# A change to a kernel

A Trainium2 kernel in raw Bass. Each change is traced through the code before it is run; then its result is given, and at the end why.

## The inputs

From the reference program:

~~~python
D_MODEL = 1024
BATCH = 1
SEQ = 256
DEPTH = 1
PLE_DIM = 256
HEAD_DIM = 64
A_Q_HEADS = 8
A_KV_HEADS = 2
A_GROUP = A_Q_HEADS // A_KV_HEADS
A_WINDOW = 128
B_HEADS = 8
B_PATTERNS = ((128, 1), (512, 4), (2048, 16))
N_HEADS_TOTAL = A_Q_HEADS + B_HEADS
A_Q = A_Q_HEADS * HEAD_DIM
A_KV = A_KV_HEADS * HEAD_DIM
B_W = B_HEADS * HEAD_DIM
D_IN = A_Q + 2 * A_KV + 3 * B_W
D_MIX = A_Q + B_W
D_FF = 2816
NUM_BUCKETS = 32
MAX_DISTANCE = 2048
BLOCK = 128
EPS = 1e-6
NEG_INF = -1e30
DEPTH_2 = 2
CTX_LEN = 256
GRID_W = 64
N_HEADS = 8
N_KV_HEADS = 2
KV_GROUP = N_HEADS // N_KV_HEADS
HEAD_DIM_2 = 128
ATTN_WIDTH = N_HEADS * HEAD_DIM_2
KV_WIDTH = N_KV_HEADS * HEAD_DIM_2
ROPE_AXIS_DIM = HEAD_DIM_2 // 2
ROPE_THETA = 10000.0
Q_BLOCK = 128
HYENA_WIDTH = D_MODEL // 2
HYENA_PROJ = 3 * HYENA_WIDTH
SHORT_CONV = 3
FILTER_EMB = 33
FILTER_BANDS = (FILTER_EMB - 1) // 2
FILTER_HIDDEN = 64
FILTER_OUT_GAIN = 0.05
DECAY_TARGET = 1e-2
FAST_DECAY_PCT = 0.3
SLOW_DECAY_PCT = 1.5
def setup_inputs(seed=0):
    out = dict(first_inputs(seed))
    for name, value in second_inputs(seed + 1).items():
        if name != "x":
            out[name + "_2"] = value
    return out
def setup_inputs(seed=0):
    import zlib
    import numpy as np
    out = dict(_drawn_inputs(seed))
    spreads = {}
    factors = {'sinks': 8.0,
     'ffn2_post_g': 3.675,
     'ple_pre_g': 4.846,
     'ctx_2': 3.844,
     'b_mod_2': 4.042,
     'q_norm_2': 8.0,
     'k_norm_2': 8.0,
     'conv_b_2': 8.0,
     'filt_freq_2': 3.848}
    for name, (base, spread) in spreads.items():
        noise = np.random.default_rng([zlib.crc32(name.encode()), seed]).standard_normal(out[name].shape)
        drawn = base * np.exp(spread * noise) if base else spread * noise
        out[name] = jnp.asarray(drawn.astype(out[name].dtype))
    for name, factor in factors.items():
        out[name] = (out[name] * factor).astype(out[name].dtype)
    return out
~~~

## The kernel

This version passes the check below. Parts that the changes do not touch are left out, as marked.

~~~python
from contextlib import ExitStack
import numpy as np
import concourse.bass as bass
from concourse import mybir
F32 = mybir.dt.float32
F32R = mybir.dt.float32r
ALU = mybir.AluOpType
ACT = mybir.ActivationFunctionType
AX = mybir.AxisListType
P = 128
D = 1024
KT = D // P
# ... lines 13 to 96 left out
    at, used = {}, []
# ... lines 98 to 104 left out
PAR_AT, PAR_USED = param_rows()
# ... lines 106 to 117 left out
def lin(i, step, const):
    return const if i is None else i * step + const
# ... lines 120 to 133 left out
def two_blocks_kernel(nc, d):
    with ExitStack() as ctx:
        sems = {}
        def S(name):
            if name not in sems:
                sems[name] = ctx.enter_context(nc.semaphore(name))
            return sems[name]
        K = 1024
        slab = 207 * K + 768
        nc.alloc_sbuf_tensor("slab", [P, slab // 4], F32)
        base = nc.sbuf_base - slab
        def at(name, shape, off, dt=F32):
            assert off + 4 * int(np.prod(shape[1:])) <= slab, name
            return nc.alloc_sbuf_tensor_at(name, shape, dt, offset=base + off)
        X = at("X", [P, KT, TB], 0)
        RAW = at("RAW", [P, RING, CH], 16 * K)
        WHI = at("WHI", [P, RING, CH], 40 * K, F32R)
        WLO = at("WLO", [P, RING, CH], 64 * K, F32R)
        AHI1, ALO1 = at("AHI1", [P, KT, TX], 88 * K, F32R), at("ALO1", [P, KT, TX], 104 * K, F32R)
        AHI2, ALO2 = at("AHI2", [P, KT, TB], 88 * K, F32R), at("ALO2", [P, KT, TB], 104 * K, F32R)
        BIAS = [at("BIAS0", [P, 8, TX], 96 * K), at("BIAS1", [P, 8, TX], 112 * K)]
        SHI1, SLO1 = at("SHI1", [P, RING, 2, TX], 120 * K, F32R), at("SLO1", [P, RING, 2, TX], 132 * K, F32R)
        SHI2, SLO2 = at("SHI2", [P, RING, 2, TB], 120 * K, F32R), at("SLO2", [P, RING, 2, TB], 132 * K, F32R)
        REL, ONEHOT = at("REL", [NBKT, 16], 126 * K), at("ONEHOT", [NBKT, 384], 127 * K)
        MASK, EXT = at("MASK", [16, 384], 138 * K), at("EXT", [16, 384], 140 * K)
        PHI, PLO = at("PHI", [P, 2, TX], 130 * K, F32R), at("PLO", [P, 2, TX], 142 * K, F32R)
        DFT = at("DFT", [P, 2, 2, TB], 120 * K)
        IDFT = at("IDFT", [P, CTILES, TX], 128 * K)
        KR = at("KR", [P, 2, 2, TX], 132 * K)
        KIZ = at("KIZ", [P, 2, 2, TX], 136 * K)
        KRX = at("KRX", [P, 2, TX], 140 * K)
        ROT = at("ROT", [P, P], 142 * K)
        HHI, HLO = at("HHI", [P, HT, TB], 120 * K, F32R), at("HLO", [P, HT, TB], 132 * K, F32R)
        A = 144 * K
        XS, CS, PST = at("XS", [P, 2, D], A), at("CS", [P, 2, D], A + 8 * K), at("PST", [P, 2, TX], A + 16 * K)
        GS = at("GS", [P, 4, P], A + 18 * K)
        HB1, HB2 = at("HB1", [P, FT, TX], A), at("HB2", [P, FT, TB], A)
        MRAW, MLO = at("MRAW", [P, RING, CH // 2], A + 24 * K), at("MLO", [P, RING, CH // 2], A + 24 * K, F32R)
        MHI = at("MHI", [P, RING, CH // 2], A + 36 * K, F32R)
        MROW = at("MROW", [4, 2 * P], 129 * K)
        SQ1, SQ2 = at("SQ1", [P, KT, TX], A), at("SQ2", [P, KT, TB], A)
        FB, TU = at("FB", [P, KT, TX], A + 8 * K), at("TU", [P, KT, TX], A + 16 * K)
        PG = at("PG", [P, KT, TX], A + 16 * K)
        Z = at("Z", [P, 18, TX], A)
        VT1 = at("VT1", [P, 10, P], A + 18 * K)
        KS = at("KS", [P, TX], A + 23 * K)
        SB1 = [at(f"SB1{i}", [P, 4, TX], A + (24 + 6 * i) * K) for i in range(2)]
        SB0 = [at(f"SB0{i}", [P, 4, P], A + (28 + 6 * i) * K) for i in range(2)]
        PT1 = [at(f"PT1{i}", [P, 4, 3 * P], A + (36 + 6 * i) * K) for i in range(2)]
        QKV = at("QKV", [P, 12, TB], A)
        VT2 = at("VT2", [P, 8, P], A + 24 * K)
        HSQ = at("HSQ", [P, 2, TB], 192 * K)
        PB = at("PB", [P, 2, 2, TB], A + 32 * K)
        PT2 = at("PT2", [P, 2, 4, TX], A + 40 * K)
        BR = at("BR", [P, 2, TX], 196 * K)
        ROPE = at("ROPE", [P, 2, TX], 198 * K)
        FW4, DEC = at("FW4", [FH, 2 * HW], A + 36 * K), at("DEC", [P, 2, HW], A + 32 * K)
        HF = at("HF", [P, 2, 2, HW], A + 40 * K)
        ZF = at("ZF", [FE, TX], 192 * K)
        FW = [at(f"FW{i}", [FE if i == 0 else FH, FH], 193 * K + 256 * i) for i in range(3)]
        FU = at("FU", [FH, 4, TX], A + 24 * K)
        HA = at("HA", [FH, 3, TX], A + 28 * K)
        HY = at("HY", [P, 12, TB], A + 24 * K)
        YS = at("YS", [P, 2, CTILES, TX], A + 32 * K)
        VTT = at("VTT", [P, 2, HW], 124 * K)
        A2HI, A2LO = at("A2HI", [P, KT, TB], A + 16 * K, F32R), at("A2LO", [P, KT, TB], A + 32 * K, F32R)
        MG = at("MG", [P, KT, TB], A)
        YF, OUTS = at("YF", [P, KT, TX], A + 16 * K), at("OUTS", [P, 2, D], A + 24 * K)
        GU = at("GU", [P, RING, 2, TX], 192 * K)
        SIL = at("SIL", [P, RING, TB], 192 * K)
        SG = at("SG", [P, 2, 2, TB], 192 * K)
        YT1, YT2 = at("YT1", [P, 2, 2, TX], 192 * K), at("YT2", [P, 2, 2, TX], 196 * K)
        P32 = at("P32", [P, 2, TX], 198 * K)
        RT = at("RT", [P, TB], 200 * K)
        PAR = at("PAR", [P, 4, P], 202 * K)
        IDENT, ONES = at("IDENT", [P, P], 204 * K), at("ONES", [P, P], 204 * K + 512)
        small = [205 * K]
        def sm(name, shape):
            t = at(name, shape, small[0])
            small[0] += (4 * int(np.prod(shape[1:])) + 31) // 32 * 32
            return t
        MOD = sm("MOD", [P, 2, 48, 2])
        GM = sm("GM", [P, 2, 2, 8, 2])
        HG = sm("HG", [P, 2, 8])
        SC = sm("SC", [P, 8, 2])
        SCR = at("SCR", [P, 8, 4], small[0], F32R)
        small[0] += 128
        MSUM = sm("MSUM", [P, 48, 4])
        STD, RC = sm("STD", [P, 40]), sm("RC", [P, 40])
        NM, SMX, RS = sm("NM", [P, 2, 8]), sm("SMX", [P, 2, 8]), sm("RS", [P, 2, 8])
        SINK, SE = sm("SINK", [P, 2, 8]), sm("SE", [P, 2, 8])
        EPSC = sm("EPSC", [P, 2])
        PS = ctx.enter_context(nc.psum_tensor("PS", [P, 8, 512], F32))
        bias_rows = nc.dram_tensor("bias_rows", (16, 384), F32).ap()
        def par(name, first=0, n=1):
            g, row, rows = PAR_AT[name]
            return PAR[:, g, row + first:row + first + n]
        def over_tokens(ap, n):
            return ap.unsqueeze(2).broadcast_to([P, ap.shape[1], n])
        def over_tiles(ap, n):
            return ap.unsqueeze(1).broadcast_to([P, n, ap.shape[1]])
        def ring1(j):
            return PS[:, 4 + j % 3, :].rearrange("p (t n) -> p t n", t=2)
        def projected(b):
            return PS[:, (5, 6, 7, 4)[b], :].rearrange("p (t n) -> p t n", t=2)
        def ringp(j):
            return PS[:, j % 3, :].rearrange("p (t n) -> p t n", t=2)
        def ring2(j, n):
            s = 2 * (j % 3)
            return PS[:, s:s + 2, :] if n == TB else PS[:, s, :].rearrange("p (t n) -> p t n", t=2)
        def acc(m, n):
            return PS[:, m, :] if n == TB else PS[:, m // 2, m % 2 * TX:m % 2 * TX + TX]
        def stat_row(n_norm, t):
            return PS[:, STAT_BANK[n_norm], 0:P * t]
        def load_rows(eng, name):
            g, row, rows = PAR_AT[name]
            src = d[name]
            dims = " ".join("abc"[:len(src.shape)])
            flat = src.rearrange(f"{dims} -> ({dims})") if len(src.shape) > 1 else src
            width = FH if g == 3 else P
            eng.dma_start(GS[row:row + rows, g, 0:width], flat.rearrange("(r n) -> r n", n=width)).then_inc(S(f"in_par{g}"), 16)
        block = ctx.enter_context(nc.Block())
        @block.sync
        def _(sp):
            def load(i, c, src, dst, half=lambda ap, t: ap[:, t * (ap.shape[1] // 2):(t + 1) * (ap.shape[1] // 2), :]):
                if c >= RING:
                    sp.wait_ge(S("lo_done"), lin(i, 3, c - RING + 1))
                for t in range(2):
                    sp.dma_start(half(dst(RAW[:, c % RING, :]), t), half(src, t)).then_inc(S(f"raw{c % RING}"), 16)
            def cols(w, n_first, k=KT, width=2 * P):
                return w.rearrange("(k p) n -> p k n", p=P)[:, :, bass.ds(n_first, width)]
            def by_k(k):
                return lambda r: r.rearrange("p (k n) -> p k n", k=k)
            def mod_load(layer, i, half):
                if half < 0:
                    return
                t = 2 * MODC * layer + half
                if t >= RING:
                    if half == 0:
                        sp.wait_ge(S("act_lo"), 3 * KT)
                    sp.wait_ge(S("mod_used"), lin(i, 6, t - RING + 1))
                k = 4 * (half % 2)
                src = cols(d["w_mod_2"][layer], lin(i, 3 * 2 * P, half // 2 * 2 * P))[:, k:k + 4, :]
                sp.dma_start(MRAW[:, t % RING, :].rearrange("p (k n) -> p k n", k=4), src)\
                  .then_inc(S(f"mod_raw{t % RING}"), 16)
            def gate_up(stage, w, layer=None):
                view = w.rearrange("(k p) (t n) -> p k t n", p=P, t=2)
                def body(i, j, c):
                    if c == 1:
# ... lines 283 to 285 left out
                    if layer == 0 and i is None and j == 1:
                        sp.dma_start(PST[:, :, :], d["p"][0, 0].rearrange("(t p) n -> p t n", p=P)).then_inc(S("in_p"), 16)
                        sp.dma_start(CS[:, :, :], d["ctx_2"][0].rearrange("(t p) n -> p t n", p=P)).then_inc(S("in_ctx"), 16)
                    if layer is not None:
# ... lines 290 to 292 left out
            def down(stage, w, layer=None):
                view = w.rearrange("(k p) n -> p k n", p=P)
                def body(i, j, c):
                    load(i, c, view[:, bass.ds(lin(i, 6, 2 * j), 2), :], by_k(2))
                    if layer is not None and i is None and j < 3:
# ... lines 298 to 315 left out
            sp.dma_start(IDENT[:, :], d["ident"]).then_inc(S("in_ident"), 16)
# ... lines 317 to 353 left out
        def _(pool):
# ... lines 355 to 400 left out
            for layer in range(2):
                ctx_over_rms(2 * layer)
                pool.wait_ge(S(f"tables{layer}"), 160)
                for r, j in enumerate((8, 0, 2, 4, 6)):
                    pool.wait_ge(S("h_rot"), 5 * layer + r + 1)
                    pool.tensor_tensor(QKV[:, j:j + 2, 0:TX], QKV[:, j:j + 2, 0:TX], over_tiles(ROPE[:, 0, :], 2), ALU.mult)\
# ... lines 407 to 410 left out
        def _(act):
# ... lines 412 to 440 left out
            def down(stage, inst, hb, shi, n):
                def body(i, j, c):
                    mods = inst < 2 and i is None
# ... lines 444 to 448 left out
                    if i is not None or j + AHEAD < FT // 2:
# ... lines 450 to 468 left out
            def silus1(stage, inst, pre):
                if inst == 0:
                    mod_hi(0, None, 0)
                def body(i, j, c):
                    if i is None and j == FT - 1:
# ... lines 474 to 482 left out
                    if i is None and j == 0:
# ... lines 484 to 487 left out
                    if inst == 0 and i is None and j == 0:
# ... lines 489 to 507 left out
            for inst, (pre, post) in enumerate(((0, 1), (4, 5))):
# ... lines 509 to 517 left out
                def project(i, j, c):
                    split_w(i, c + AHEAD)
                    if i is None and j == 0:
# ... lines 521 to 598 left out
            for layer in range(2):
# ... lines 600 to 721 left out
                def silus2(i, j, c):
                    if i is None and j == FT - 1:
# ... lines 724 to 737 left out
        def _(dve):
# ... lines 739 to 758 left out
            def down(stage, inst, hb, shi, slo, n):
                def body(i, j, c):
                    mods = inst < 2 and i is None and j < MODC - FT
# ... lines 762 to 764 left out
                    if i is not None or j + AHEAD < FT // 2:
# ... lines 766 to 788 left out
            dve.memset(ONES[:, :], 1.0).then_inc(S("const"), 1)
# ... lines 790 to 820 left out
            for inst, (pre, post) in enumerate(((0, 1), (4, 5))):
                f = f"ffn{inst + 1}"
                def hidden1(i, j, c):
                    if i is None and j == FT - 1:
                        first_hidden(inst, HB1, SHI1, SLO1, TX)
                    if i is None and j == 0:
# ... lines 827 to 833 left out
                    if i is None and j == 0:
                        norm_row(pre, 2)
                    dve.wait_ge(S("pe_done"), lin(i, 3, c + 1))
                    dve.tensor_tensor(GU[:, j % RING, :, :], ring1(j), over_tiles(RT[:, 0:TX], 2), ALU.mult)\
# ... lines 838 to 842 left out
                    if inst == 0 and i is None:
# ... lines 844 to 864 left out
                def z_tiles(i, j, c):
                    split_w(i, c + AHEAD)
                    if i is None and j == 0:
                        norm_row(2, 2)
                    dve.wait_ge(S("pe_done"), lin(i, 3, c + 1))
                    dve.tensor_tensor(GU[:, j % RING, :, :], ring1(j), over_tiles(RT[:, 0:TX], 2), ALU.mult)\
                       .then_inc(S("zt"), 1)
                    dve.wait_ge(S("zt"), lin(i, 6, 2 * j + 1))
                    g, row, _ = PAR_AT["b_in"]
# ... lines 874 to 888 left out
                def score_maxima(g):
# ... lines 890 to 901 left out
                    sinks = over_tiles(SINK[:, 1, 4 * g:4 * g + 4], 2)
# ... lines 903 to 955 left out
            for j in range(4):
# ... lines 957 to 964 left out
                dve.tensor_tensor(GU[:, j % RING, :, :], ringp(j), over_tiles(RT[:, 0:TX], 2), ALU.mult).then_inc(S("pg"), 1)
# ... lines 966 to 1002 left out
            for layer in range(2):
# ... lines 1004 to 1044 left out
                def rotated(r, tile):
# ... lines 1046 to 1048 left out
                    dve.tensor_tensor(BR[:, :, :], PS[:, 7, :].rearrange("p (t n) -> p t n", t=2), over_tiles(ROPE[:, 1, :], 2),
# ... lines 1050 to 1210 left out
                def hidden2(i, j, c):
                    if i is None and j == FT - 1:
# ... lines 1213 to 1231 left out
        def _(pe):
            def product(out, whi, wlo, xhi, xlo, first, last, shared=False):
                pe.matmul(out, whi, xhi, start=first, stop=False, skip_group_check=shared)
                pe.matmul(out, whi, xlo, start=False, stop=False, skip_group_check=shared)
                return pe.matmul(out, wlo, xhi, start=False, stop=last, skip_group_check=shared)
            def weights(c, t, k, width):
                a = k * width + t * P
                return WHI[:, c % RING, a:a + P], WLO[:, c % RING, a:a + P]
            def chunk_ready(i, c):
                pe.wait_ge(S("lo_done"), lin(i, 3, c + 1))
            def by_columns(i, c, outs, hi, lo, n, k_tiles=KT, width=2 * P, ready=None, turn=None):
                chunk_ready(i, c)
                for t, out in enumerate(outs):
                    if turn and t:
                        mod_row_ready(*turn)
                    for k in range(k_tiles):
                        if turn and t and k == 1:
                            mod_turn()
                        if ready and t == 0:
                            ready(k)
                        last = product(out, *weights(c, t, k, width), hi[:, k, 0:n], lo[:, k, 0:n], k == 0, k == k_tiles - 1)
                last.then_inc(S("pe_done"), 1)
            def by_halves(c, outs, hi, lo, x_lo, ctx_lo):
                chunk_ready(None, c)
                for half, (sem, before) in enumerate((x_lo, ctx_lo)):
                    g = slice(TX * half, TX * half + TX)
                    for t, out in enumerate(outs):
                        for k in range(KT):
                            if t == 0:
                                pe.wait_ge(S(sem), before + k + 1)
                            last = product(out[:, g], *weights(c, t, k, 2 * P), hi[:, k, g], lo[:, k, g],
                                           half == 0 and k == 0, k == KT - 1, shared=True)
                last.then_inc(S("pe_done"), 1)
            def down(stage, inst, shi, slo, n):
                def body(i, j, c):
                    chunk_ready(i, c)
                    pe.wait_ge(S("hs_lo"), lin(i, 3, FT // 2 * inst + j + 1))
                    end = i is None and j == FT // 2 - 1
                    for m in range(KT):
                        if m == KT // 2 and inst < 2 and i is None and j <= MODC - FT:
                            mod_row_ready(inst, None, FT + j - 1)
                            mod_turn()
                        for kk in range(2):
                            start = i is None and j == 0 and kk == 0 and (n == TB or m % 2 == 0)
                            last = product(acc(m, n), *weights(c, m, kk, D), shi[:, j % RING, kk, 0:n],
                                           slo[:, j % RING, kk, 0:n], start, end and kk == 1, shared=True)
                    last.then_inc(S("pe_done"), 1)
                    if stage in ("ffn1_dn", "ffn2_dn") and i is None and j < MODC - FT:
                        modulation(inst, None, FT + j)
                steps(pe, stage, body, tail=2)
            def mod_row_ready(layer, i, g):
                pe.wait_ge(S("mod_row"), lin(i, 3, MODC * layer + g + 1))
            def mod_turn():
                for t in range(2):
                    last = pe.transpose(PS[:, 7, 4 * t:4 * t + 4], MROW[:, t * P:t * P + P], IDENT[0:4, 0:4])
                last.then_inc(S("mod_tr"), 1)
            def modulation(layer, i, g):
                if g:
                    pe.wait_ge(S("mod_col"), lin(i, 3, MODC * layer + g))
                for hh in range(2):
                    t = 2 * (MODC * layer + g) + hh
                    pe.wait_ge(S("mod_lo"), lin(i, 6, t + 1))
                    for kk in range(4):
                        k = 4 * hh + kk
                        for w in (MHI, MLO):
                            last = pe.matmul(PS[0:4, 7, TX:TB], SCR[:, k, :], w[:, t % RING, kk * 2 * P:kk * 2 * P + 2 * P],
                                             start=k == 0 and w is MHI, stop=k == KT - 1 and w is MLO)
                    last.then_inc(S("mod_used"), 1)
            def norm_sums(n_norm, t, src):
                for k in range(KT):
                    pe.wait_ge(S("n_sq"), KT * n_norm + k + 1)
                    last = pe.matmul(stat_row(n_norm, t), ONES[:, :], src[:, k, 0:P * t], start=k == 0, stop=k == KT - 1)
                last.then_inc(S("n_ss"), 1)
# ... lines 1305 to 1310 stand in the diff
            pe.wait_ge(S("in_x"), 16)
            for b in range(4):
                for k in (2 * b, 2 * b + 1):
                    for t in range(2):
                        last = pe.transpose(PS[:, b, k % 2 * TX + t * P:k % 2 * TX + t * P + P], XS[:, t, k * P:k * P + P], IDENT[:, :])
                last.then_inc(S("tr_x"), 1)
            for n, g in enumerate((0, 2)):
                rows = PAR_USED[g]
                pe.wait_ge(S(f"in_par{g}"), 16 * sum(at[0] == g for at in PAR_AT.values()))
                pe.transpose(PS[:, 4 + n, 0:rows], GS[0:rows, g, :], IDENT[0:rows, 0:rows]).then_inc(S("tr_par"), 1)
            pe.wait_ge(S("const"), 3)
            def later_parameters():
                for n, g in enumerate((1, 3)):
                    rows = PAR_USED[g]
                    pe.wait_ge(S(f"in_par{g}"), 16 * sum(at[0] == g for at in PAR_AT.values()))
                    last = pe.transpose(PS[:, 1, n * P:n * P + rows], GS[0:rows, g, :], IDENT[0:rows, 0:rows])
                last.then_inc(S("tr_par"), 1)
                pe.wait_ge(S("in_p"), 16)
                for k in range(2):
                    for t in range(2):
                        last = pe.transpose(PS[:, 2, k * TX + t * P:k * TX + t * P + P], PST[:, t, k * P:k * P + P], IDENT[:, :])
                last.then_inc(S("tr_p"), 1)
                pe.wait_ge(S("in_bias"), 48)
                pe.matmul(PS[0:16, 3, 0:384], REL[:, :], ONEHOT[:, :], start=True, stop=True).then_inc(S("mm_ext"), 1)
            def context():
                pe.wait_ge(S("in_ctx"), 16)
                pe.wait_ge(S("n_std"), 1)
                pe.wait_ge(S("par_ev"), 4)
                pe.wait_ge(S("p_ev"), 1)
                pe.wait_ge(S("ext_ev"), 1)
                for b in range(4):
                    for k in (2 * b, 2 * b + 1):
                        for t in range(2):
                            last = pe.transpose(PS[:, b, k % 2 * TX + t * P:k % 2 * TX + t * P + P], CS[:, t, k * P:k * P + P],
                                                IDENT[:, :])
                    last.then_inc(S("tr_c"), 1)
            for inst, (pre, post) in enumerate(((0, 1), (4, 5))):
                f = f"ffn{inst + 1}"
                def gate_up(i, j, c):
                    first = i is None and j == 0
                    if first and inst == 0:
                        pe.wait_ge(S("par_ev"), 2)
                        pe.wait_ge(S("x_ev"), 4)
                    if j >= RING:
                        pe.wait_ge(S("gu"), lin(i, 3, FT * inst + j - RING + 1))
                    out = ring1(j)
                    by_columns(i, c, [out[:, 0, :], out[:, 1, :]], AHI1, ALO1, TX,
                               ready=wait_k("act_lo", 3 * KT * inst) if first else None,
                               turn=(inst, i, j - 1) if j else None)
                    if i is None and j == 0 and inst == 0:
                        pe.wait_ge(S("sc_lo"), 1)
                    modulation(inst, i, j)
                    if i is None and j == 0:
                        norm_sum_added(2 * inst, pre)
                    if inst == 0 and i is None:
                        if j == 0:
                            later_parameters()
                        elif j == 1:
                            context()
                steps(pe, f + "_gu", gate_up)
                if inst == 0:
                    pe.wait_ge(S("c_ev"), 4)
                down(f + "_dn", inst, SHI1, SLO1, TX)
# ... lines 1374 to 1386 stand in the diff
                    if g:
                        pe.wait_ge(S("a_sb"), 3 * g)
                    else:
                        pe.wait_ge(S("zt"), 18)
                    for hl in (0, 2, 1, 3):
                        h = 4 * g + hl
                        p0 = 64 * (h % 2)
                        if hl == 1:
                            pe.wait_ge(S("a_even"), g + 1)
                        if h < 8:
                            q = Z[p0:p0 + 64, h // 2, :]
                            k = Z[p0:p0 + 64, 4, :] if h // 4 == h % 2 else KS[p0:p0 + 64, :]
                        else:
                            q, k = Z[p0:p0 + 64, 6 + (h - 8) // 2, :], Z[p0:p0 + 64, 10 + (h - 8) // 2, :]
                        pe.matmul(PS[:, hl % 2, hl // 2 * TX:hl // 2 * TX + TX], q[:, P:TX], k[:, :], start=True, stop=True)
                        last = pe.matmul(PS[:, 2, hl * P:hl * P + P], q[:, 0:P], k[:, 0:P], start=True, stop=True)
                        if hl == 2:
                            last.then_inc(S("a_even"), 1)
                    last.then_inc(S("a_s"), 1)
                def keys_first(g):
                    s = g % 2
                    pe.wait_ge(S("a_p"), g + 1)
                    pe.wait_ge(S("a_p0"), g + 1)
                    if g:
                        pe.wait_ge(S("a_pt"), g)
                    else:
                        pe.wait_ge(S("vt_ev"), 3)
                    for hl in range(4):
                        for src, col in ((SB0[s][:, hl, :], 0), (SB1[s][:, hl, 0:P], P), (SB1[s][:, hl, P:TX], 2 * P)):
                            last = pe.transpose(PS[:, 3 + hl, col:col + P], src, IDENT[:, :])
                    last.then_inc(S("a_tr"), 1)
                def mixed(g):
                    s = g % 2
                    pe.wait_ge(S("a_pt"), g + 1)
                    if g:
                        pe.wait_ge(S("act_lo"), 2 * KT + 2 * g)
                    for hl in range(4):
                        h = 4 * g + hl
                        p0 = 64 * (h % 2)
                        v, c0 = (0, 64 * g) if h < 8 else (2 + 2 * ((h - 8) // 2), p0)
                        out = PS[p0:p0 + 64, 7, hl // 2 * TX:hl // 2 * TX + TX]
                        pe.matmul(out, VT1[:, v, c0:c0 + 64], PT1[s][:, hl, 0:TX], start=True, stop=False)
                        last = pe.matmul(out[:, P:TX], VT1[:, v + 1, c0:c0 + 64], PT1[s][:, hl, TX:3 * P], start=False, stop=True)
                    last.then_inc(S("a_pv"), 1)
                pe.wait_ge(S("ks"), 32)
                scores(0)
                for b in range(3):
                    for a in range(4 * b, min(4 * b + 4, 10)):
                        tile = 5 if a < 2 else 13 + a // 2
                        last = pe.transpose(PS[:, 3 + b, a % 4 * P:a % 4 * P + P], Z[:, tile, a % 2 * P:a % 2 * P + P], IDENT[:, :])
                    last.then_inc(S("vt_tr"), 1)
                for g in range(4):
                    if g < 3:
                        scores(g + 1)
                    if g:
                        mixed(g - 1)
                    keys_first(g)
                mixed(3)
                for j in range(4):
                    if j >= RING:
                        pe.wait_ge(S("f_ev"), j - RING + 1)
                    out = ring1(j)
# ... lines 1449 to 1454 stand in the diff
            c = FIRST["ple_proj"]
            chunk_ready(None, c)
            for m in range(KT):
                if m == 6:
                    pe.wait_ge(S("n_std"), 6)
                for k in range(2):
                    last = product(projected(m // 2)[:, m % 2, :], *weights(c, m, k, D), PHI[:, k, :], PLO[:, k, :], k == 0, k == 1)
            last.then_inc(S("pe_done"), 1)
            for j in range(4):
                if j < RING:
                    pe.wait_ge(S("xt"), 2 * KT + 2 * j + 2)
                else:
                    pe.wait_ge(S("pg"), j - RING + 1)
# ... lines 1468 to 1476 stand in the diff
                    if l == 0:
                        pe.wait_ge(S(f"tables{layer}"), 160)
                    else:
                        pe.wait_ge(S("f_h"), 3 * layer + l)
                    pe.matmul(PS[0:FH, 7, 0:TX], FW[l][:, :], ZF[:, :] if l == 0 else HA[:, l - 1, :], start=True, stop=True)\
                      .then_inc(S("f_mm"), 1)
                def taps(t):
                    if t == 0:
                        pe.wait_ge(S("f_h"), 3 * layer + 3)
                        pe.wait_ge(S("n_std"), 9 + 2 * layer)
                    else:
                        pe.wait_ge(S("f_dec"), 4 * layer + 2)
                    for r in range(2):
                        last = pe.matmul(PS[:, 6 + r, :], HA[:, 2, t * P:t * P + P], FW4[:, r * HW:r * HW + HW],
                                         start=True, stop=True)
                    last.then_inc(S("f_taps"), 1)
                def spectrum(half):
                    if half == 0:
                        pe.wait_ge(S("f_dec"), 4 * layer + 4)
                    else:
                        pe.wait_ge(S("f_kc"), 5 * layer + 3)
                    for ct in (2 * half, 2 * half + 1):
                        for r in range(2):
                            for t in range(2):
                                last = pe.matmul(PS[:, 6 + ct % 2, :], DFT[:, r, t, ct * P:ct * P + P], HF[:, t, r, :],
# ... lines 1502 to 1507 stand in the diff
                    n = TB if layer == 0 or q >= 4 else TX
                    if q >= RING:
                        pe.wait_ge(S("qkv_ev"), 6 * layer + q - RING + 1)
                    out = ring2(q, n)
                    outs = [out[:, 0, :], out[:, 1, :]]
                    if q == 0 and layer == 0:
                        by_halves(FIRST[f"qkv{layer}"], outs, AHI2, ALO2, ("act_lo", 5 * KT), ("ctx_lo", 0))
                    else:
                        if q == 4 and layer == 1:
                            pe.wait_ge(S("ctx_lo"), 3 * KT)
                        by_columns(None, FIRST[f"qkv{layer}"] + q, outs, AHI2, ALO2, n,
                                   ready=wait_k("act_lo", KT * (5 + 2 * layer)) if q == 0 else None)
                    beside[q]()
                tq = nt // P
                def key_sums():
                    pe.wait_ge(S("h_sq"), 5 * layer + 1)
                    pe.wait_ge(S("f_fix"), 2 * layer + 2)
                    for kv in range(2):
                        last = pe.matmul(PS[:, 6 + kv, :], ONES[:, :], HSQ[:, kv, :], start=True, stop=True)
                    last.then_inc(S("h_ss"), 1)
                def query_sums(pair):
                    pe.wait_ge(S("h_sq"), 5 * layer + pair + 2)
                    for h in (2 * pair, 2 * pair + 1):
                        for t in range(tq):
                            last = pe.matmul(PS[:, 6, h * tq + t:h * tq + t + 1], HSQ[:, h % 2, t * P:t * P + P], ONES[:, 0:1],
                                             start=True, stop=True)
                    last.then_inc(S("h_ss"), 1)
                def rotate(r, tile):
                    if r == 0:
                        pe.wait_ge(S("h_kn"), 2 * layer + 2)
                    else:
                        pe.wait_ge(S("h_gain"), 4 * layer + r)
                        pe.wait_ge(S("h_sin"), 5 * layer + r)
                    for j in range(2):
                        last = pe.matmul(PS[:, 7, j * TX:j * TX + TX], ROT[:, :], QKV[:, tile + j, 0:TX], start=True, stop=True)
                    last.then_inc(S("h_rot"), 1)
                for q in range(6):
                    if q < RING:
                        pe.wait_ge(S("qkv_ev"), 6 * layer + q + RING + 1)
                    else:
                        pe.wait_ge(S("hy_taps"), 24 * layer + 4 * (q - RING + 1))
                    out = ring2(q, nt)
                    by_columns(None, FIRST[f"hy{layer}"] + q, [out[:, 0, :], out[:, 1, :]], AHI2, ALO2, nt)
                    if q == 0:
                        spectrum(1)
                    elif q == 1:
                        key_sums()
                    elif q >= 3:
                        rotate(q - 3, (8, 0, 2)[q - 3])
                        query_sums(q - 3)
                rotate(3, 4)
                query_sums(3)
                rotate(4, 6)
                groups = nt // TX
                def turned(grp):
                    pe.wait_ge(S("hy_v"), HT * (layer + 1))
                    pe.wait_ge(S("hy_taps"), 24 * (layer + 1))
                    if grp:
                        pe.wait_ge(S("y_vt"), 2 * layer + grp)
                    for t in range(2):
                        for m in range(HT):
                            last = pe.transpose(PS[:, t, m * P:m * P + P], HY[:, 8 + m, TX * grp + t * P:TX * grp + t * P + P],
                                                IDENT[:, :])
                    last.then_inc(S("y_tr"), 1)
                def forward(y):
                    h = y % 2
                    y += 4 * layer
                    pe.wait_ge(S("y_vt"), y // 2 + 1)
                    if y >= 2:
                        pe.wait_ge(S("y_mul"), 7 * (y - 1))
# ... lines 1578 to 1598 left out
                    inverse(0)
                    forward(2)
                    inverse(1)
                    forward(3)
                last_y = 2 * groups - 1
                units = [(0, h) for h in range(NH2)] + ([(1, h) for h in range(NH2)] if layer == 0 else [])
                u0 = 2 * NH2 * layer
                def scores2(u):
                    grp, h = units[u]
                    if u >= 2:
                        pe.wait_ge(S("b_ex"), 2 * (u0 + u - 1))
                    for t in range(2):
                        q = QKV[:, h, TX * grp + t * P:TX * grp + t * P + P]
                        if grp == 0:
                            last = pe.matmul(PS[:, 2 * (u % 2) + t, :], q, QKV[:, 8 + h // 4, :], start=True, stop=True)
                        else:
                            last = pe.matmul(PS[:, 2 * (u % 2), TX * t:TX * t + TX], q, QKV[:, 8 + h // 4, TX:TB], start=True, stop=True)
                    last.then_inc(S("b_s"), 1)
                def values(u):
                    grp, h = units[u]
                    pe.wait_ge(S("b_pt"), u0 + u + 1)
                    if u >= 2:
                        pe.wait_ge(S("b_o"), u0 + u - 1)
                    kts = range(4) if grp == 0 else range(2, 4)
                    for a, kt in enumerate(kts):
                        last = pe.matmul(PS[:, 6 + u % 2, 0:TX], VT2[:, 2 * kt + h // 4, :], PT2[:, u % 2, a, :],
                                         start=a == 0, stop=a == len(kts) - 1)
                    last.then_inc(S("b_pv"), 1)
                pe.wait_ge(S("h_sum"), 5 * (layer + 1))
                scores2(0)
                inverse(last_y - 1)
                inverse(last_y)
                for a in range(8):
                    last = pe.transpose(PS[:, 4 + a // 4, a % 4 * P:a % 4 * P + P], QKV[:, 10 + a % 2, a // 2 * P:a // 2 * P + P],
                                        IDENT[:, :])
                last.then_inc(S("v_tr"), 1)
                for u, (grp, h) in enumerate(units):
                    if u + 1 < len(units):
                        scores2(u + 1)
                    if u:
                        values(u - 1)
                    if u == 0:
                        pe.wait_ge(S("v_ev"), layer + 1)
                    pe.wait_ge(S("b_p"), 2 * (u0 + u) + 2)
                    for a in range(4 if grp == 0 else 2):
                        for t in range(2):
                            last = pe.transpose(PS[:, 4 + a // 2, a % 2 * TX + t * P:a % 2 * TX + t * P + P],
                                                PB[:, u % 2, t, a * P:a * P + P], IDENT[:, :])
                    last.then_inc(S("b_tr"), 1)
                values(len(units) - 1)
                for j in range(2):
                    if j == 0:
                        pe.wait_ge(S("b_o"), u0 + len(units))
                    outs = [PS[:, 4 * j + t, 0:nt] for t in range(4)]
                    by_columns(None, FIRST[f"oh{layer}"] + j, outs, HHI, HLO, nt, k_tiles=HT, width=4 * P,
                               ready=wait_k("hh_lo", HT * layer) if j == 0 else None)
                def mix(i, m):
                    c = FIRST[f"mix{layer}"] + 3 * m
                    for g, (hi, lo) in enumerate(((AHI2, ALO2), (AHI2, ALO2), (A2HI, A2LO))):
                        if m == 0:
                            if g == 0:
                                pe.wait_ge(S("oh_ev"), 2 * (layer + 1))
                            if g == 2:
                                pe.wait_ge(S("a2_lo"), KT * (layer + 1))
                        elif g < 2:
                            pe.wait_ge(S("gate"), lin(i, 2, 8 * layer + 2 * (m - 1) + g + 1))
                        else:
                            pe.wait_ge(S("merge"), lin(i, 3, 12 * layer + 3 * (m - 1) + 2))
                        out = ring2(g, nt)
                        by_columns(i, c + g, [out[:, 0, :], out[:, 1, :]], hi, lo, nt)
# ... lines 1669 to 1674 stand in the diff
                        pe.wait_ge(S("xo"), 2 * KT * layer + 2 * (nt // TX))
                    out = ring2(j, nt)
# ... lines 1677 to 1682 stand in the diff
                        pe.wait_ge(S("h"), lin(i, 3, FT * inst + j - RING + 1))
                    out = ring2(j, nt)
                    outs = [out[:, 0, :], out[:, 1, :]]
                    if i is None and j == 0 and layer == 0:
                        by_halves(c, outs, AHI2, ALO2, ("act_lo", 6 * KT), ("ctx_lo", KT))
                    else:
                        by_columns(i, c, outs, AHI2, ALO2, nt,
                                   ready=wait_k("act_lo", KT * (6 + 2 * layer)) if i is None and j == 0 else None)
                steps(pe, f"gu{layer}", gate_up2)
                pe.wait_ge(S("h"), FT * (inst + 1))
                down(f"dn{layer}", inst, SHI2, SLO2, nt)
            pe.wait_ge(S("xd"), 3 * KT)
            norm_sums(12, 2, SQ1)
            for t in range(2):
                for a in range(2):
                    for k in range(4 * a, 4 * a + 4):
                        pe.wait_ge(S("yf"), k + 1)
                        last = pe.transpose(PS[:, 2 * t + a, k % 4 * P:k % 4 * P + P], YF[:, k, t * P:t * P + P], IDENT[:, :])
                    last.then_inc(S("out_tr"), 1)
_NAMES = ["x", "p", "rel_bias", "ffn1_pre_g", "ffn1_w_gu", "ffn1_w_down", "ffn1_post_g", "attn_pre_g", "w_in", "b_in",
          "sinks", "w_out", "b_out", "attn_post_g", "ffn2_pre_g", "ffn2_w_gu", "ffn2_w_down", "ffn2_post_g",
          "ple_pre_g", "w_ple_gate", "w_ple_proj", "ple_post_g", "c_2", "ctx_2", "c_ctx_2", "w_mod_2", "b_mod_2",
          "norm_mix_2", "w_in_2", "q_norm_2", "k_norm_2", "conv_w_2", "conv_b_2", "filt_w1_2", "filt_b1_2",
          "filt_w2_2", "filt_b2_2", "filt_w3_2", "filt_b3_2", "filt_w4_2", "filt_freq_2", "hyena_bias_2",
          "w_o_attn_2", "w_o_hyena_2", "w_out_2", "norm_ffn_2", "w_gate_up_2", "w_down_2", "norm_final_2"]
def kernel(**inputs):
    import concourse.bacc as bacc
    from concourse.bass_utils import run_bass_kernel_spmd
    nc = bacc.Bacc("TRN2", target_bir_lowering=False, num_devices=1)
    tensors = {n: np.ascontiguousarray(inputs[n]) for n in _NAMES}
    tensors.update(shape_tables())
    arrays, aps = {}, {}
    for name, a in tensors.items():
        arrays[f"in_{name}_dram"] = a
        aps[name] = nc.dram_tensor(f"in_{name}_dram", a.shape, mybir.dt.from_np(a.dtype), kind="ExternalInput").ap()
    aps["out"] = nc.dram_tensor("out_0_dram", (1, TX, D), F32, kind="ExternalOutput").ap()
    two_blocks_kernel(nc, aps)
    r = run_bass_kernel_spmd(nc, [arrays], core_ids=[0])
    return r.results[0]["out_0_dram"]
~~~

## The check

Each version is built for the chip and then run in the instruction-level simulator with its race detector on. The run must end, and the outputs must be finite and agree with the reference within bounds. A version can fail by a data race, a semaphore race, a deadlock, NaN or inf, wrong values, a read of memory that it has not written, or a refusal by the build. The simulator fills memory that was never written with NaN and refuses most reads of bytes that still belong to an earlier tile. The race detector takes semaphore waits and drains, with what follows from them, as order. Queue order serves between TensorE's matmuls and transposes, except in the row-tile case below; on another engine it does not order a compute instruction's write after an earlier compute instruction's read, whatever the distance. It also counts as data races, when nothing orders them, two engines on one PSUM bank and 32-partition quadrant, reads included; two matmuls from different row tiles of one tiling mode into one bank and quadrant; and two Pool instructions in which different Q7 cores both read or both write the same 16 partitions, the cores being counted from each operand's start partition. A wait on an engine's compute instruction covers its earlier compute instructions. Most reads of SBUF or PSUM bytes last written under another tensor's name are refused, padding included.

## Change 1, to the kernel above

~~~diff
--- before.py
+++ after.py
@@ -1305,6 +1305,9 @@
             def norm_sum_added(count, n_norm):
                 pe.wait_ge(S("n_pre"), 3 * count + 3)
                 pe.matmul(stat_row(n_norm, 2), ONES[:, :], SQ1[:, 0, :], start=True, stop=True).then_inc(S("n_ss"), 1)
+            def keep_clock(bank, n):
+                for _ in range(n):
+                    pe.matmul(PS[:, bank, 0:2 * P], ONES[:, :], over_tiles(IDENT[:, :], 2), start=True, stop=True)
             def wait_k(sem, before):
                 return lambda k: pe.wait_ge(S(sem), before + k + 1)
             pe.wait_ge(S("in_ident"), 16)
@@ -1374,13 +1377,14 @@
                 norm_sums(post, 2, SQ1)
                 if inst == 1:
                     break
+                keep_clock(7, 9)
                 def project(i, j, c):
                     if j >= RING:
                         pe.wait_ge(S("zt"), lin(i, 6, 2 * (j - RING) + 1))
                     out = ring1(j)
                     by_columns(i, c, [out[:, 0, :], out[:, 1, :]], AHI1, ALO1, TX,
                                ready=wait_k("act_lo", KT) if i is None and j == 0 else None)
-                    if i is None and j == 0:
+                    if i is None and j == 1:
                         norm_sum_added(1, 2)
                 steps(pe, "b1_in", project)
                 def scores(g):
@@ -1449,6 +1453,7 @@
                     by_columns(None, FIRST["b1_out"] + j, [out[:, 0, :], out[:, 1, :]], AHI1, ALO1, TX,
                                ready=wait_k("act_lo", 2 * KT) if j == 0 else None)
                 norm_sums(3, 2, SQ1)
+                keep_clock(7, 11)
             pe.wait_ge(S("p_lo"), 1)
             pe.wait_ge(S("gu"), 2 * FT)
             pe.wait_ge(S("mod_col"), 2 * MODC)
@@ -1468,9 +1473,10 @@
                 out = ringp(j)
                 by_columns(None, FIRST["ple_gate"] + j, [out[:, 0, :], out[:, 1, :]], AHI1, ALO1, TX,
                            ready=wait_k("act_lo", 4 * KT) if j == 0 else None)
-                if j == 0:
+                if j == 1:
                     norm_sum_added(3, 6)
             norm_sums(7, 2, SQ1)
+            keep_clock(7, 9)
             for layer in range(2):
                 nt = TB if layer == 0 else TX
                 def network(l):
@@ -1502,6 +1508,7 @@
                                                  start=r + t == 0, stop=r + t == 2)
                     last.then_inc(S("f_k"), 1)
                 norm_sums(8 + 2 * layer, 4, SQ2)
+                keep_clock(7, 9)
                 beside = [lambda: network(0), lambda: network(1), lambda: network(2), lambda: taps(0), lambda: taps(1),
                           lambda: spectrum(0)]
                 for q in range(6):
@@ -1669,6 +1676,7 @@
                 mix(None, 0)
                 with pe.Fori(0, 3) as i:
                     mix(i, 1)
+                keep_clock(7, (9, 5)[layer])
                 pe.wait_ge(S("merge"), 12 * (layer + 1))
                 for j in range(4):
                     if j >= RING:
@@ -1677,6 +1685,7 @@
                     by_columns(None, FIRST[f"out{layer}"] + j, [out[:, 0, :], out[:, 1, :]], AHI2, ALO2, nt,
                                ready=wait_k("mg_lo", KT * layer) if j == 0 else None)
                 norm_sums(9 + 2 * layer, nt // P, SQ2)
+                keep_clock(7, 9)
                 inst = 2 + layer
                 def gate_up2(i, j, c):
                     if j >= RING:
~~~

### Trace

1. The diff, hunk by hunk.
   - Adds `keep_clock(bank, n)`: n TensorE matmuls, `ONES` stationary, `IDENT` broadcast twice as moving, writing `PS[:, bank, 0:256]`. No wait, no increment.
   - Block 1, instance 0: nine such matmuls on bank 7 after `norm_sums(1, ...)`. In `project`, `norm_sum_added(1, 2)` moves from j=0 to j=1.
   - After `norm_sums(3, 2, SQ1)`: eleven on bank 7.
   - PLE: `norm_sum_added(3, 6)` moves from j=0 to j=1.
   - After `norm_sums(7, ...)`: nine.
   - After `norm_sums(8 + 2 * layer, 4, SQ2)`: nine per layer.
   - After the mix loop: nine or five.
   - After `norm_sums(9 + 2 * layer, ...)`: nine.

2. Is the new operand form legal? `ONES[:, :]` is [128,128] F32 and `over_tiles(IDENT[:, :], 2)` is [128,2,128] with a zero step in the middle, 256 elements against a [128,256] output. Output is 1 KiB inside one 2 KiB bank, and partitions come from dim 0. Moving size 256 is below 512. The output is two-dimensional and the moving operand three-dimensional; the element counts agree. Both tensors are written before use: the stream waits `in_ident` 16 and `const` 3 first. `start=True, stop=True` makes each a complete group.

3. Does any later code read what these matmuls leave in bank 7? Later users start afresh: `network` writes bank 7 with `start=True`, `mixed` starts with `start=True`, `modulation` starts at k=0, `projected(2)` starts at k=0, and `down` at n=TB starts for each m at j=0. All are TensorE instructions behind in program order; the Trainium skill's PSUM page says matmuls start and complete in program order. Nothing consumes the filler values.

4. First site: who used bank 7 before? Ffn1 accumulators at TX are `acc(m)` = banks 0 to 3, `ring1` is 4 to 6. Bank 7 holds modulation rows at columns 256:512 and the turned columns 0:8. `MODC` and `FT` come from 6·1024/256 = 24 and 2816/128 = 22, so `modulation` runs for g=22, 23 at j=0, 1 and `mod_turn` for g=21, 22, 23 at j=0, 1, 2. The row read of g=23 precedes `mod_row` 24, which PE waits for at j=2.
   Can the last column read still be running at `keep_clock`? Its lines are left out. PE then waits `hs_lo` for j=3 up to 10 and eight `n_sq` values before the filler. A wait on an engine's compute instruction covers its earlier compute instructions, and the reader, which must be VectorE or ScalarE, takes part in that chain for eight more steps. The printed lines give no route for the read to stay behind them.

5. Is bank 7 itself a statistics bank, so that filler would overwrite a sum before it is read? `STAT_BANK` is left out; other lines narrow it.
   - Norm 0: `later_parameters` writes 1, 2, 3 straight after, and `context` waits `n_std` 1 before bank 0. This points to bank 0.
   - Norm 5: PE writes 5, 6, 7 for m=0..5 and only waits `n_std` 6 before m=6, bank 4. So norm 5 lies in 4.
   - Norm 1 has the same surroundings as norm 5.
   - Norm 8: `network(0)` writes bank 7 with no direct `n_std` wait; `taps` waits `n_std` 9 before writing 6 and 7. That fits bank 6 better than 7.
   - Norms 3, 7, 9 and 11 cannot be fixed from printed lines.
   If one of them were 7, filler would race with the `n_std` reader. No printed line shows that.

6. Move of norm 2 to j=1: does PE reach j=1 without the norm? At j=0, VectorE runs `split_w(i, c + AHEAD)` before `norm_row(2, 2)`, which needs the sum; ScalarE's `project` also splits first. So chunk 1 is split before either engine blocks. PE at j=1 waits only `chunk_ready` before its products (j<RING=3, so no `zt` wait), then issues the sum after bank 5's products, once `n_pre` has reached 6. `norm_row` unblocks, `zt` 1 follows, and j=3 waits `zt` 1. No cycle closes.

7. Does the delay endanger `SQ1[:, 0, :]`, which shares address A with `Z`? `Z` is filled after VectorE's first `zt`, itself after `norm_row(2, 2)`, which depends on `n_ss`. The read therefore precedes the overwrite through that chain. As to the statistic's bank, j=1 and j=2 wrote banks 5 and 6 unguarded in the passing version, and j=0's bank 4 awaits `norm_row` before it is read, so it cannot be 4 to 6.

8. Move of norm 6 to j=1: PE at j=1 waits `xt` 2·8+4 = 20 and a weight chunk, not `pg`; `pg` is first needed at j=3. `xt` counts the `TU` terms that Pool adds to X, already needed for `n_pre` 12, so norm 6 does not gate it. The splits inside the VectorE loop are left out; the printed `GU` line needs the statistic, and weights run `AHEAD` as elsewhere. Bank: `ringp` is 0 to 2, and j=1 and j=2 wrote 1 and 2 without an `n_std` wait before, so the statistic is elsewhere. `SQ1` is next rewritten for norm 7, after all of this.

9. Filler after norm 3: the last use of bank 7 is `mixed(3)`. `by_columns` for `b1_out` waits `act_lo` up to 24, whose tiles 6 and 7 are made from the group 3 output, so the read is done. After norm 7: `projected(2)`, tiles 4 and 5 in bank 7, feeds the products squared for norm 7, and all eight `n_sq` are waited.

10. Filler after norm 10: ffn accumulators of layer 0 at n=TB fill banks 0 to 7, `acc(7)` being bank 7. Could tile 7 still be under read? `norm_sums` waits `n_sq` 8·10+8 for k=7, and that square is of the X tile updated from bank 7. The filler stands after the last wait, so the read is ordered. For norm 8, bank 7's last reader was the projection, earlier still.

11. Filler after mix: bank 7 was the `oh` output t=3 at j=1. `mix(None, 0)` waits `oh_ev` 2·(layer+1), both evacuations; mix uses `ring2`, banks 0 to 5. After norms 9 and 11 no other writer has touched bank 7 in between.

12. Weighing. The riskiest new access is the bank 7 filler right after each statistic and after the modulation reads; it is closed by the `n_sq`, `hs_lo` and `oh_ev` waits, with the residual doubt on the unseen bank of norms 3, 7, 9 and 11. Both moved sums avoid a cycle because splits run ahead. The forecast is a pass.

Verdict before the run: it passes the check (chance of passing: 74 in 100).

### Result

The version passed the check. It also gave the right result on a Trainium2 chip.

## Why change 1 passed

A near version read memory that it had not written, or went out of bounds:

~~~text
RuntimeError: Attempt to read data for sbuf tensor STEADY_135 (id: 93) accessed memory that's potentially conflicting with
  - IDENT_133 (line 147, 
~~~

From that version to this one:

~~~diff
--- before.py
+++ after.py
@@ -208,5 +208,4 @@
         PAR = at("PAR", [P, 4, P], 202 * K)
         IDENT, ONES = at("IDENT", [P, P], 204 * K), at("ONES", [P, P], 204 * K + 512)
-        STEADY = at("STEADY", [P, 2 * P], 204 * K)
         small = [205 * K]
         def sm(name, shape):
@@ -1309,5 +1308,5 @@
             def keep_clock(bank, n):
                 for _ in range(n):
-                    pe.matmul(PS[:, bank, 0:2 * P], ONES[:, :], STEADY[:, :], start=True, stop=True)
+                    pe.matmul(PS[:, bank, 0:2 * P], ONES[:, :], over_tiles(IDENT[:, :], 2), start=True, stop=True)
             def wait_k(sem, before):
                 return lambda k: pe.wait_ge(S(sem), before + k + 1)
@@ -1365,5 +1364,5 @@
                         pe.wait_ge(S("sc_lo"), 1)
                     modulation(inst, i, j)
-                    if i is None and j == (0, 1)[inst]:
+                    if i is None and j == 0:
                         norm_sum_added(2 * inst, pre)
                     if inst == 0 and i is None:
~~~

The easiest place to break was the moving operand of the filler matmul. It must be 256 elements wide, and its bytes must have been written under the name it reads. `over_tiles(IDENT[:, :], 2)` reads `IDENT` itself, with a zero step repeating its 128 columns. The stream has already waited `in_ident` 16, and it waits `const` 3 for `ONES` before any filler.

The near version read `STEADY`, allocated as `[P, 2 * P]` F32 at `204 * K`. Its 1,024 bytes per partition cover `IDENT` at `204 * K` (512 bytes) and `ONES` at `204 * K + 512` (512 bytes). No printed line writes `STEADY`. The message names a read of `STEADY_135` conflicting with `IDENT_133` and then breaks off. The deciding rule comes from the check: "Most reads of SBUF or PSUM bytes last written under another tensor's name are refused, padding included". The bytes were filled, only under other names, so harm on a chip is unlikely (not run).

The writes to bank 7 have their own guards. `norm_sums` waits for every `n_sq` before the filler, and `mix(None, 0)` waits `oh_ev`. Every printed later accumulation in that bank begins with `start=True`, so no filler value is added to a result.

The trace in hindsight. Step 2 decided it: both operands are read under their own names after `in_ident` and `const`, although the step never states the check's name rule that the near version broke. Step 4 rested on the left-out reader of the turned columns, step 5 on the left-out `STAT_BANK`, and steps 6 and 8 on left-out `AHEAD` and loop lines. Recounted: `mod_row` 24 at j=2, `xt` 20 at j=1, `act_lo` up to 24 and `n_sq` 88 all agree with the code. The pass settles, for the simulator, that no filler in bank 7 meets an unordered statistic or modulation reader, and that moving the two sums to j=1 closes no cycle. The separately reported chip result was right too.

To carry over. When filler matmuls need a wider moving operand, check that every byte they read was last written under the tensor name they use; a matmul's read through a new name laid over two filled tensors, with nothing written under that name, is refused, while a zero-step view of a written tensor passes.
